# A change to a kernel

A Trainium2 kernel in raw Bass. Each change is traced through the code before it is run; then its result is given, and at the end why.

## The inputs

From the reference program:

~~~python
D_MODEL = 1024
BATCH = 1
SEQ = 256
DEPTH = 1
D_MIX = D_MODEL
HEAD_DIM = 64
D_ATTN = D_MIX // 2
N_Q_HEADS = D_ATTN // HEAD_DIM
N_KV_HEADS = 2
Q_PER_KV = N_Q_HEADS // N_KV_HEADS
WINDOW = 128
BLOCK = WINDOW
D_SSM = D_MIX - D_ATTN
SSM_GROUP = 16
N_SSM_GROUPS = D_SSM // SSM_GROUP
STATE = 64
D_KV = N_KV_HEADS * HEAD_DIM
D_IN = D_ATTN + 2 * D_KV + D_SSM
D_FF = ((8 * D_MODEL // 3 + 127) // 128) * 128
N_MOD = 9
EPS = 1e-6
DEPTH_2 = 2
RMS_EPS = 1e-6
D_FF_2 = 2816
MACARON_WEIGHT = 0.5
N_EVEN = (DEPTH_2 + 1) // 2
N_ODD = DEPTH_2 // 2
POOL_WIDTH = D_MODEL // 2
POOL_GROUPS = 4
POOL_GROUP_DIM = POOL_WIDTH // POOL_GROUPS
POOL_WINDOWS = (2, 4, 8, 16)
HYENA_WIDTH = D_MODEL // 2
HYENA_ORDER = 2
HYENA_SHORT_CONV = 3
HYENA_POS_DIM = 33
HYENA_FILTER_HIDDEN = 64
HYENA_FAST_DECAY_PCT = 0.3
HYENA_SLOW_DECAY_PCT = 1.5
HYENA_DECAY_TARGET = 1e-2
EVEN_IN_WIDTH = POOL_WIDTH + (HYENA_ORDER + 1) * HYENA_WIDTH
EVEN_OUT_WIDTH = POOL_WIDTH + HYENA_WIDTH
def setup_inputs(seed=0):
    out = dict(first_inputs(seed))
    for name, value in second_inputs(seed + 1).items():
        if name != "x":
            out[name + "_2"] = value
    return out
def setup_inputs(seed=0):
    import zlib
    import numpy as np
    out = dict(_drawn_inputs(seed))
    spreads = {}
    factors = {'g_pre_ff1': 3.622,
     'g_post_ff1': 4.798,
     'ssm_a_re': 8.0,
     'ssm_log_step': 2.886,
     'ssm_b_re': 3.159,
     'ssm_b_im': 3.277,
     'ssm_c_re': 3.066,
     'ssm_c_im': 3.217,
     'ssm_b_glu': 8.0,
     'g_attn_out': 2.694,
     'g_ssm_out': 3.086,
     'g_pre_ff2': 3.872,
     'g_post_ff2': 5.959,
     'pool_scale_2': 3.084,
     'mla_q_norm_g_2': 8.0,
     'mla_kv_norm_g_2': 8.0}
    for name, (base, spread) in spreads.items():
        noise = np.random.default_rng([zlib.crc32(name.encode()), seed]).standard_normal(out[name].shape)
        drawn = base * np.exp(spread * noise) if base else spread * noise
        out[name] = __import__('jax').numpy.asarray(drawn.astype(out[name].dtype))
    for name, factor in factors.items():
        out[name] = (out[name] * factor).astype(out[name].dtype)
    return out
~~~

## The kernel

This version passes the check below. Parts that the changes do not touch are left out, as marked.

~~~python
import math
from contextlib import ExitStack
import numpy as np
import concourse.bass as bass
from concourse import mybir
F32 = mybir.dt.float32
F32R = mybir.dt.float32r
I32 = mybir.dt.int32
ALU = mybir.AluOpType
ACT = mybir.ActivationFunctionType
AX = mybir.AxisListType
P = 128
D = 1024
KT = D // P
SEQ = 256
MT = SEQ // P
# ... lines 17 to 20 left out
EPS = 1e-6
HEADS, HD = 8, 64
# ... lines 23 to 29 left out
STAGES = [("ffn", 0), ("mix1", 0), ("ffn", 1), ("ffn", 2), ("mix2", 0), ("ffn", 3),
          ("ffn", 4), ("mix3", 0), ("ffn", 5)]
SIZE = {"ffn": FFN_PANELS, "mix1": MIX1_PANELS, "mix2": MIX2_PANELS, "mix3": MIX3_PANELS}
FIRST = {}
# ... lines 34 to 37 left out
COLS = {}
# ... lines 39 to 53 left out
def build_program(nc, panels, ada, cols, rows, sinks, ssm_mats, tables, pool_mats, rope, near,
                  pool_w, decay, mlp_w, feats, x_in, out, spectrum, last_stage):
    ctx = ExitStack()
    with ctx:
        def sb(name, shape, dt=F32):
            return ctx.enter_context(nc.sbuf_tensor(name, shape, dt))
        def sem(name):
            return ctx.enter_context(nc.semaphore(name))
        X = sb("X", [P, MT, D])
# ... lines 63 to 65 left out
        h_hi = sb("h_hi", [P, KT, SEQ], F32R)
        h_lo = sb("h_lo", [P, KT, SEQ], F32R)
        f_hi = sb("f_hi", [P, 2, SEQ], F32R)
        f_lo = sb("f_lo", [P, 2, SEQ], F32R)
        C = sb("C", [P, N_COLS])
        ident = sb("ident", [P, P])
        ones = sb("ones", [P, P])
        mods = sb("mods", [P, 6, KT])
        pre_scale = sb("pre_scale", [P, 3, KT])
        stat = sb("stat", [P, 64])
        par = sb("par", [P, 20, 16])
        ARENA = 26112
        arena = sb("arena", [P, ARENA])
        def region(at, *shape):
            size = int(np.prod(shape))
            assert at + size <= ARENA, (at, shape)
            v = arena[:, at:at + size]
            if len(shape) == 2:
                return v.rearrange("p (a b) -> p a b", b=shape[1])
# ... lines 85 to 92 stand in the diff
        gate_rows = region(11264, 3, D)
        ssm_raw = region(11264, 4, 256)
        rot_tmp = region(11264, 16, 128)
        b_rows = region(13312, 2, 512)
# ... lines 97 to 99 left out
        ffn_buf = region(25088, 4, SEQ)
        def col(name, i=0, n=1):
            at, _ = COLS[name]
            return C[:, at + i:at + i + n]
        bank = [ctx.enter_context(nc.psum_tensor(f"bank{i}", [P, 512], F32)) for i in range(8)]
# ... lines 105 to 107 left out
        lo_ready = sem("lo_ready")
        panel_used = sem("panel_used")
# ... lines 110 to 113 left out
        class Order:
            def __init__(self, eng, s):
                self.eng, self.s, self.n = eng, s, 0
            def __call__(self, ins):
                self.n += 1
                ins.then_inc(self.s, 1)
                self.eng.wait_ge(self.s, self.n)
        def then(eng, ins, s, value):
            ins.then_inc(s, 1)
            eng.wait_ge(s, value)
        def split_hi(act, g0, i=0):
            slot = g0 % RING
            act.wait_ge(raw_loaded[slot], 16 * (g0 // RING + 1) + 16 * i)
            if g0 >= RING:
                act.wait_ge(panel_used, g0 - (RING - 1) + RING * i)
            act.activation(w_hi[:, slot, :], raw[:, slot, :], ACT.Copy).then_inc(hi_ready, 1)
        def split_lo(dve, g0, i=0):
            slot = g0 % RING
            dve.wait_ge(hi_ready, g0 + 1 + RING * i)
            dve.tensor_tensor(w_lo[:, slot, :], raw[:, slot, :], w_hi[:, slot, :].bitcast(F32),
                              ALU.subtract).then_inc(lo_ready, 1)
# ... lines 135 to 139 left out
                split_lo(dve, g)
        def product3(pe, out_ap, wh, wl, xh, xl, start, stop, weights_move=False):
            last = None
            for n, (w, x) in enumerate(((wh, xh), (wh, xl), (wl, xh))):
# ... lines 144 to 161 stand in the diff
            for m in range(MT):
                t = slice(m * P, (m + 1) * P)
                for n in range(2):
# ... lines 165 to 258 stand in the diff
                token_product(pe, g, f_hi[:, f % 2, :], f_lo[:, f % 2, :], start, stop, i)
            def tiles(lo, hi):
                with pe.Fori(lo, hi) as i:
                    up(2, i)
# ... lines 263 to 273 left out
            else:
                tiles(0, FT // 2 - 1)
            down(FT - 1, stop=True)
        def ffn_act(act, n):
# ... lines 278 to 284 stand in the diff
                               ACT.Copy).then_inc(f_hi_done, 1)
            def tiles(lo, hi):
                with act.Fori(lo, hi) as i:
                    for f in (2, 3):
# ... lines 289 to 305 left out
        def ffn_dve(dve, n):
            base, s0 = FIRST[("ffn", n)], FT * n
            def hidden(f, i=0):
                dve.wait_ge(silu_done, s0 + f + 1 + 2 * i)
# ... lines 310 to 316 stand in the diff
            def tiles(lo, hi, with_ada=False):
                with dve.Fori(lo, hi) as i:
                    for f in (2, 3):
                        for j in range(3):
# ... lines 321 to 334 left out
            for f in (FT - 2, FT - 1):
                dve_panels(dve, base + 3 * f + 2, 3)
                hidden(f)
# ... lines 338 to 376 stand in the diff
        const_ready = sem("const_ready")
        column_sums = sem("column_sums")
        mods_done = sem("mods_done")
# ... lines 380 to 382 left out
        c_act = stat[:, 16:16 + KT]
        def ada_add(dve, chunk, k, i=0):
# ... lines 385 to 388 left out
            src = ada_ring[:, slot, :]
# ... lines 390 to 393 left out
            else:
                dve.tensor_scalar(dst, src, c_act[:, 0:1], None, ALU.mult).then_inc(ada_used, 1)
        def sum_columns(pe, part, at):
            mm = None
            for k in range(KT):
                mm = pe.matmul(bank[7][:, at + k:at + k + 1], part[:, k * P:(k + 1) * P],
# ... lines 400 to 721 left out
        NEGMAX, SUMS, SINK, RDEN = range(4)
# ... lines 723 to 757 left out
        root_done = sem("root_done")
        M1 = FIRST[("mix1", 0)]
        def m1_projection_pe(pe):
# ... lines 761 to 767 stand in the diff
            b = bank[4 + head % 2]
            if head >= 2:
                pe.wait_ge(sc_biased, head - 1)
# ... lines 771 to 773 left out
        def attention_values_pe(pe, head):
# ... lines 775 to 778 left out
            for c in range(3):
                tr = pe.transpose(b[:, c * P:(c + 1) * P], scores[:, head, c * P:(c + 1) * P], ident[:, :])
            tr.then_inc(p_in_psum, 1)
# ... lines 782 to 791 left out
        def input_pe(pe, s):
# ... lines 793 to 795 left out
            for part in range(2):
                mm = pe.matmul(bank[2 + s % 2][:, part * SEQ:(part + 1) * SEQ], b_turned[r, part, q, :],
                               u_t[r, q, :], start=True, stop=True)
            mm.then_inc(bu_done, 1)
        def output_pe(pe, s):
# ... lines 801 to 803 left out
            for n, (part, term) in enumerate(((0, 0), (2, 1), (2, 2), (1, 3))):
                mm = pe.matmul(o, c_rows[:, part, s, :], rot_out[:, s % 2, term, :], start=n == 0,
                               stop=n == 3)
            mm.then_inc(y_done, 1)
        def mix1_pe(pe):
            m1_projection_pe(pe)
            pe.wait_ge(m1_evac, 10)
            for m in range(MT):
                tr = pe.transpose(bank[4][:, m * P:(m + 1) * P], v_t[:, m * P:(m + 1) * P], ident[:, :])
            tr.then_inc(v_turned, 1)
# ... lines 814 to 836 left out
            for n in range(4):
                slot_at = M1 + 10 + n // 2
                pe.wait_ge(lo_ready, slot_at + 1)
                mm = channel_product(pe, bank[2 + n // 2][:, (n % 2) * SEQ:(n % 2 + 1) * SEQ], slot_at,
                                     k_tiles=4, at=(n % 2) * 512, k0=4, used=n % 2 == 1)
# ... lines 842 to 845 left out
            for k in range(KT):
                pe.wait_ge(m_lo, k // 2 + 1)
                token_product(pe, M1 + 12 + k, h_hi[:, k, :], h_lo[:, k, :], k == 0, k == KT - 1)
        def turn_attention_pe(pe):
            pe.wait_ge(attn_scaled, 2)
            for k in range(4):
                for m in range(MT):
                    tr = pe.transpose(bank[4 + k // 2][:, (k % 2) * SEQ + m * P:(k % 2) * SEQ + m * P + P],
                                      attn[:, m, k * P:(k + 1) * P], ident[:, :])
                if k % 2:
                    tr.then_inc(attn_turned, 1)
        def mix1_act(act, order):
# ... lines 858 to 864 stand in the diff
                    ins = act.activation(q_t[:, j - 4, :], src, ACT.Copy, scale=HD ** -0.5)
                else:
                    ins = act.activation(k_t if j == 8 else v_t, src, ACT.Copy)
                ins.then_inc(m1_evac, 1)
            act_panels(act, M1 + 13, 3)
            act.wait_ge(v_turned, 1)
            act.activation(v_tok[:, :, :].rearrange("p m c -> p (m c)"), bank[4][:, 0:SEQ],
                           ACT.Copy).then_inc(v_ready, 1)
            act.wait_ge(sc_max, 3)
            order(act.activation(m1_small[:, SINK, :], m1_small[:, SINK, :], ACT.Exp))
            for head in range(8):
                for b, c in ((0, slice(0, P)), (1, slice(P, 3 * P))):
                    i = 2 * head + b
                    act.activation(scores[:, head, c], scores[:, head, c], ACT.Exp,
                                   bias=m1_small[:, NEGMAX, i:i + 1],
                                   accum_out=m1_small[:, SUMS, i:i + 1]).then_inc(sc_exp, 1)
            for head in range(8):
# ... lines 882 to 884 left out
                act.activation(p_turned[:, head % 2, :], bank[4 + head % 2][:, 0:384],
                               ACT.Copy).then_inc(p_evac, 1)
            for m in range(MT):
                act.wait_ge(attn_done, m + 1)
                act.activation(region(1024 * m, 512), attn[:, m, :], ACT.Square,
                               accum_out=stat[:, 32 + m:33 + m]).then_inc(attn_squares, 1)
            for k in range(4):
                act.wait_ge(attn_turned, k // 2 + 1)
                act.activation(h32[:, k, :], bank[4 + k // 2][:, (k % 2) * SEQ:(k % 2 + 1) * SEQ],
                               ACT.Copy, scale=col("g_attn", k)).then_inc(m_evac, 1)
            for b in range(2):
                act.wait_ge(m_evac, 2 * b + 2)
                act.activation(h_hi[:, 2 * b:2 * b + 2, :], h32[:, 2 * b:2 * b + 2, :],
                               ACT.Copy).then_inc(m_hi, 1)
            for b in range(2):
# ... lines 900 to 902 left out
                act.activation(h_hi[:, 4 + 2 * b:6 + 2 * b, :], y32[:, r, :], ACT.Copy).then_inc(y_hi, 1)
            for n in range(4):
                act.wait_ge(panel_used, M1 + 11 + n // 2)
                act.activation(gate_in[:, n, :], bank[2 + n // 2][:, (n % 2) * SEQ:(n % 2 + 1) * SEQ],
                               ACT.Sigmoid, bias=col("b_glu", n)).then_inc(sig_done, 1)
            act_panels(act, M1 + 16, 2)
            for n in range(4):
# ... lines 910 to 912 left out
                act.activation(y_squares[:, n % 2, :], gate_in[:, n, :], ACT.Square).then_inc(gsq_done, 1)
            act.wait_ge(gsum_done, 4)
            order(act.activation(rms_row, bank[4][:, 0:SEQ], ACT.Copy, scale=1.0 / 512, bias=EPS))
            act.activation(rms_row, rms_row, ACT.Sqrt).then_inc(root_done, 1)
            for b in range(2, 4):
                act.wait_ge(m_evac, 2 * b + 2)
                act.activation(h_hi[:, 2 * b:2 * b + 2, :], h32[:, 2 * b:2 * b + 2, :],
                               ACT.Copy).then_inc(m_hi, 1)
            act_panels(act, M1 + 18, 5)
# ... lines 922 to 928 stand in the diff
                if s >= 2:
                    pool.wait_ge(y_done, s - 1)
                z = rot_in[:, 1, :, :]
# ... lines 932 to 935 left out
                if s == 13:
                    for m in range(MT):
                        pool.wait_ge(attn_squares, m + 1)
                        ss = stat[:, 32 + m:33 + m]
                        order(pool.tensor_scalar(ss, ss, 1.0 / 512, EPS, ALU.mult, ALU.add))
                        pool.tensor_tensor(ss, ss, stat[:, MINUS_HALF:MINUS_HALF + 1],
                                           ALU.pow).then_inc(attn_rstd, 1)
# ... lines 943 to 960 left out
        def mix1_dve(dve, order):
# ... lines 962 to 964 left out
            def bias(head):
# ... lines 966 to 973 left out
            def maxima():
# ... lines 975 to 979 left out
                for b in range(2):
                    dve.tensor_tensor(sx[:, :, b], sink_row, mx[:, :, b], ALU.subtract).then_inc(sc_max, 1)
# ... lines 982 to 1078 left out
        def mix2_loads(pool):
            pool.wait_ge(x_done, 12)
# ... lines 1081 to 1087 left out
        def forward_pe(pe, first_bank, o):
            pe.wait_ge(z_evac, MT * (o + 1))
            for f in range(2):
                for s in range(2):
                    for m in range(MT):
                        mm = pe.matmul(bank[first_bank + 2 * f + s][:, :],
                                       forward[:, s, m, f * P:(f + 1) * P], z_tok[:, m, :],
                                       start=m == 0, stop=m == MT - 1)
                    mm.then_inc(z_spectrum, 1)
        def inverse_pe(pe, o):
            pe.wait_ge(spectra_product, 4 * o + 4)
            for c in range(4):
                for f in range(2):
                    for s in range(2):
                        mm = pe.matmul(bank[6 + c // 2][:, (c % 2) * SEQ:(c % 2 + 1) * SEQ],
                                       product[:, 2 * f + s, c * P:(c + 1) * P], inverse[:, s, f, :],
                                       start=f + s == 0, stop=f + s == 2)
                mm.then_inc(z_back, 1)
        def turn_z_pe(pe, first_bank):
            for m in range(MT):
                for c in range(4):
                    tr = pe.transpose(bank[first_bank + m][:, c * P:(c + 1) * P],
                                      conv[:, c, m * P:(m + 1) * P], ident[:, :])
                tr.then_inc(z_turned, 1)
        def mix2_pe(pe):
            for j in range(4):
                g = M2 + j
# ... lines 1115 to 1120 stand in the diff
                                      h_hi[:, k, t], h_lo[:, k, t], k == 0, k == KT - 1,
                                      weights_move=True)
                mm.then_inc(panel_used, 1)
            def parts(lo, hi):
                for j in range(lo, hi):
                    if j >= 2:
                        pe.wait_ge(conv_done, j - 1)
                    channel_product(pe, bank[4 + j % 2][:, 0:SEQ], M2 + 4 + j)
# ... lines 1129 to 1131 left out
            for g in range(4):
                for m in range(MT):
                    mm = pe.matmul(bank[6 + g // 2][:, (g % 2) * SEQ:(g % 2 + 1) * SEQ],
                                   a_tok[:, m, g * P:(g + 1) * P], averages[:, MT * g + m, :],
                                   start=m == 0, stop=m == MT - 1)
                if g % 2:
                    mm.then_inc(averages_done, 1)
# ... lines 1139 to 1141 left out
            for g in range(4):
                if g % 2 == 0:
                    pe.wait_ge(averages_evac, g // 2 + 1)
                mm = pe.matmul(bank[6 + g // 2][:, (g % 2) * SEQ:(g % 2 + 1) * SEQ], pool_ws[:, g, :],
                               averaged[:, g, :], start=True, stop=True)
                if g % 2:
                    mm.then_inc(grouped_done, 1)
# ... lines 1149 to 1161 left out
        def mix2_act(act, order):
            def centre(j):
                act.wait_ge(panel_used, M2 + 5 + j)
                tile = (j + 8) % 12
                act.activation(conv[:, j, :], bank[4 + j % 2][:, 0:SEQ], ACT.Identity,
                               scale=col("conv_w", 12 + tile),
                               bias=col("conv_b", tile)).then_inc(conv_centre, 1)
            def evac_z(first_bank, n):
                for m in range(MT):
                    act.wait_ge(z_turned, n + m + 1)
                    act.activation(z_tok[:, m, :], bank[first_bank + m][:, :], ACT.Copy).then_inc(z_evac, 1)
            def high(b):
                r = slice(2 * b, 2 * b + 2)
                act.activation(h_hi[:, r, :], h32[:, r, :], ACT.Copy).then_inc(m2_hi, 1)
            act_panels(act, M2 + 3, 4)
            act.wait_ge(panel_used, M2 + 4)
            for m in range(MT):
                act.activation(a_tok[:, m, :], bank[m][:, :], ACT.Copy).then_inc(a_evac, 1)
# ... lines 1180 to 1299 left out
        m3_lo = sem("m3_lo")
        M3 = FIRST[("mix3", 0)]
        def mix3_loads(pool):
            pool.wait_ge(x_done, 20)
# ... lines 1304 to 1310 stand in the diff
                               latent_sq[:, n, :], start=n != 1, stop=n != 0)
            mm.then_inc(latent_sums, 1)
            pe.wait_ge(latent_lo, 1)
            for n in range(8):
                channel_product(pe, bank[4 + n // 2][:, SEQ * (n % 2):SEQ * (n % 2) + SEQ],
                                M3 + 4 + n // 4, k_tiles=2, at=256 * (n % 4), used=n % 4 == 3)
            pe.wait_ge(k_rope_done, 1)
            for n in range(8):
                channel_product(pe, bank[n // 2][:, SEQ * (n % 2):SEQ * (n % 2) + SEQ],
                                M3 + 6 + n // 4, k_tiles=2, at=256 * (n % 4), used=n % 4 == 3)
            for n in range(8):
                if n % 2 == 0:
                    pe.wait_ge(q_evac, n // 2 + 1)
# ... lines 1324 to 1330 stand in the diff
                for m in range(MT):
                    mm = pe.matmul(bank[4 + h % 2][:, SEQ * m:SEQ * m + SEQ],
                                   q_rows[0:QK, h, P * m:P * m + P], k_rows[0:QK, h, :],
                                   start=True, stop=True)
                mm.then_inc(scored, 1)
            def turn(h):
# ... lines 1337 to 1339 left out
                for m in range(MT):
                    for c in range(MT):
                        tr = pe.transpose(bank[6 + h % 2][:, SEQ * c + P * m:SEQ * c + P * m + P],
                                          probs[:, h % 2, SEQ * m + P * c:SEQ * m + P * c + P], ident[:, :])
                tr.then_inc(probs_turned, 1)
            def weigh(h):
                pe.wait_ge(probs_evac, h + 1)
                for m in range(MT):
                    for c in range(MT):
                        mm = pe.matmul(bank[2 * m + h // 8][:, 64 * (h % 8):64 * (h % 8) + 64],
                                       probs_by_key[:, h % 2, SEQ * c + P * m:SEQ * c + P * m + P],
                                       values[:, c, 64 * h:64 * h + 64], start=c == 0, stop=c == 1)
                mm.then_inc(head_done, 1)
# ... lines 1353 to 1364 left out
            for b in range(4):
                pe.wait_ge(divided, 2 + b // 2 * 2)
                for j in range(2):
                    for m in range(MT):
                        tr = pe.transpose(bank[4 + b][:, j * SEQ + m * P:j * SEQ + (m + 1) * P],
                                          attended[:, m, (2 * b + j) * P:(2 * b + j + 1) * P], ident[:, :])
                tr.then_inc(attended_turned, 1)
# ... lines 1372 to 1379 left out
        def mix3_act(act, order):
            act_panels(act, M3 + 3, 3)
            act.wait_ge(panel_used, M3 + 2)
            act.activation(latent_sq[:, 0:2, :].rearrange("p t q -> p (t q)"), bank[0][:, :],
                           ACT.Square).then_inc(latent_squares, 1)
            act.wait_ge(panel_used, M3 + 3)
            act.activation(latent_sq[:, 2, :], bank[1][:, 0:SEQ], ACT.Square).then_inc(latent_squares, 1)
# ... lines 1387 to 1392 left out
            act.activation(h_hi[:, 0:3, :], latent[:, :, :], ACT.Copy).then_inc(latent_hi, 1)
# ... lines 1394 to 1427 left out
        def mix3_dve(dve, order):
# ... lines 1429 to 1447 left out
            dve.tensor_tensor(h_lo[:, 0:3, :], latent[:, :, :], h_hi[:, 0:3, :].bitcast(F32),
                              ALU.subtract).then_inc(latent_lo, 1)
            dve_panels(dve, M3 + 6, 4)
            dve.wait_ge(panel_used, M3 + 8)
# ... lines 1452 to 1462 left out
            dve.wait_ge(panel_used, M3 + 9)
            for b in range(2, 4):
                for odd in range(2):
                    ins = dve.tensor_copy(by_head(k_rows, b, odd), of_bank(b, odd))
                    if odd:
                        ins.then_inc(kv_dve, 1)
                    else:
                        order(ins)
            dve.wait_ge(panel_used, M3 + 10)
# ... lines 1472 to 1502 left out
            for b in range(4):
                dve.wait_ge(m3_hi, b + 1)
                r = slice(2 * b, 2 * b + 2)
                dve.tensor_tensor(h_lo[:, r, :].rearrange("p k t -> p (k t)"), bank[4 + b][:, :],
                                  h_hi[:, r, :].bitcast(F32).rearrange("p k t -> p (k t)"),
                                  ALU.subtract).then_inc(m3_lo, 1)
            dve_panels(dve, M3 + 16, 5)
# ... lines 1510 to 1517 stand in the diff
                slot = g0 % RING
                if g0 >= RING:
                    sp.wait_ge(lo_ready, g0 - (RING - 1) + RING * i)
                sp.dma_start(raw[:, slot, :], panels[g0 + RING * i]).then_inc(raw_loaded[slot], 16)
# ... lines 1522 to 1527 left out
            sp.dma_start(X[:, :, :], x_in.rearrange("(m p) d -> p m d", p=P)).then_inc(x_loaded, 16)
# ... lines 1529 to 1547 left out
        def _(pool):
            order = Order(pool, pool_order)
            pool.memset(ones[:, :], 1.0).then_inc(const_ready, 1)
            pool.memset(stat[:, MINUS_HALF - 1:MINUS_HALF + 1], -0.5).then_inc(const_ready, 1)
# ... lines 1552 to 1556 left out
            for at, (kind, n) in enumerate(stages):
                if kind == "mix1":
                    mix1_pool(pool, order)
                if at < 3:
                    add_pool(pool, at, order)
                norm_pool(pool, at + 1, order)
                if at == 2:
                    mix2_loads(pool)
                if at == 4:
                    mix3_loads(pool)
# ... lines 1567 to 1574 stand in the diff
            order = Order(act, act_order)
            act.dma_start(ident[:, :], tables[0]).then_inc(small_loaded, 16)
            act.dma_start(feat_t, feats).then_inc(spec_loaded, 16)
# ... lines 1578 to 1604 left out
        def _(dve):
            order = Order(dve, dve_order)
            ada_next = iter(range(16))
            def spare():
                a = next(ada_next, None)
                if a is not None:
# ... lines 1611 to 1615 left out
                spare()
            spectrum_dve(dve, order, spare)
            for _ in range(16):
# ... lines 1619 to 1625 stand in the diff
                    if n == 0:
                        ada_rest_dve(dve, order)
                elif kind == "mix1":
                    mix1_dve(dve, order)
                elif kind == "mix2":
# ... lines 1631 to 1646 stand in the diff
            pe.wait_ge(small_loaded, 32)
            spectrum_pe(pe)
            ada_first_pe(pe)
            norm_pe(pe, 0)
            for at, (kind, n) in enumerate(stages):
                if kind == "ffn":
                    ffn_pe(pe, n)
                elif kind == "mix1":
                    mix1_pe(pe)
                elif kind == "mix2":
# ... lines 1657 to 1659 left out
                if at + 1 < len(stages):
                    norm_pe(pe, at + 1)
def stream_of_panels(a):
# ... lines 1663 to 1667 left out
    def ffn(gate, up, down):
        g, u, d = columns(gate), columns(up), down.reshape(FT, P, D)
        order = [g[0], u[0]]
# ... lines 1671 to 1699 left out
    for kind, n in STAGES:
# ... lines 1701 to 1733 left out
        hi = np.clip(t - w // 2 + w, 0, SEQ)
# ... lines 1735 to 1785 left out
    result = run_bass_kernel_spmd(nc, [arrays], core_ids=[0])
    return result.results[0]["out"].reshape(1, SEQ, D)
~~~

## The check

Each version is built for the chip and then run in the instruction-level simulator with its race detector on. The run must end, and the outputs must be finite and agree with the reference within bounds. A version can fail by a data race, a semaphore race, a deadlock, NaN or inf, wrong values, a read of memory that it has not written, or a refusal by the build. The simulator fills memory that was never written with NaN and refuses most reads of bytes that still belong to an earlier tile.

## Change 1, to the kernel above

~~~diff
--- before.py
+++ after.py
@@ -85,8 +85,9 @@
             if len(shape) == 3:
                 return v.rearrange("p (a b c) -> p a b c", b=shape[1], c=shape[2])
             return v
-        xhat = region(0, MT, D)
+        gated_sum = region(0, MT, D)
         h32 = region(2048, KT, SEQ)
+        squares = region(2048, 4, 512)
         acc = region(0, 7, D)
         acc0 = region(4096, 2, D)
         ada_ring = region(7168, ADA_RING, D)
@@ -144,18 +145,20 @@
                 a, b = (x, w) if weights_move else (w, x)
                 last = pe.matmul(out_ap, a, b, start=start and n == 0, stop=stop and n == 2)
             return last
-        def channel_product(pe, out_ap, g0, i=0, k_tiles=KT, at=0, k0=0, used=True):
+        def channel_product(pe, out_ap, g0, i=0, k_tiles=KT, at=0, k0=0, used=True, norm=None):
             slot = g0 % RING
             pe.wait_ge(lo_ready, g0 + 1 + RING * i)
             mm = None
             for k in range(k_tiles):
                 w = slice(at + k * P, at + (k + 1) * P)
+                if norm is not None:
+                    pe.wait_ge(h_lo_done, KT * norm + k + 1)
                 mm = product3(pe, out_ap, w_hi[:, slot, w], w_lo[:, slot, w], h_hi[:, k0 + k, :],
                               h_lo[:, k0 + k, :], k == 0, k == k_tiles - 1)
             if used:
                 mm.then_inc(panel_used, 1)
             return mm
-        def token_product(pe, g0, xh, xl, start, stop, i=0):
+        def token_product(pe, g0, xh, xl, start, stop, i=0, result=True):
             slot = g0 % RING
             pe.wait_ge(lo_ready, g0 + 1 + RING * i)
             mm = None
@@ -165,94 +168,97 @@
                     w = slice(n * 512, (n + 1) * 512)
                     mm = product3(pe, bank[2 * m + n][:, :], w_hi[:, slot, w], w_lo[:, slot, w],
                                   xh[:, t], xl[:, t], start, stop, weights_move=True)
+                    if stop and result and 2 * m + n < 3:
+                        mm.then_inc(result_ready, 1)
             mm.then_inc(panel_used, 1)
+        result_ready = sem("result_ready")
         square_done = sem("square_done")
         rstd_done = sem("rstd_done")
-        xhat_done = sem("xhat_done")
+        diag_done = sem("diag_done")
         turned = sem("turned")
-        evac_act = sem("evac_act")
-        evac_dve = sem("evac_dve")
         h_hi_done = sem("h_hi_done")
         h_lo_done = sem("h_lo_done")
         x_done = sem("x_done")
-        SS, RS = 0, 2
+        SS, RS, RSS, RRS = 0, 4, 6, 10
         MINUS_HALF = 63
+        diag = sb("diag", [P, MT, P])
         def norm_scalars(n):
             if n in (0, 1, 2):
                 return pre_scale[:, n, :], mods[:, 2 * n, :]
             at, _ = COLS["norm_g"]
             return C[:, at + (n - 3) * KT:at + (n - 2) * KT], None
+        def mean_square(act, q, source, at):
+            return act.activation(squares[:, q, :], source, ACT.Square, scale=D ** -0.5,
+                                  accum_out=stat[:, at + q:at + q + 1])
+        def quarter(q):
+            return slice((q % 2) * 512, (q % 2) * 512 + 512)
         def norm_act_squares(act, n):
-            act.wait_ge(x_done, 4 * n) if n else act.wait_ge(x_loaded, 16)
-            for m in range(MT):
-                act.activation(xhat[:, m, :], X[:, m, :], ACT.Square,
-                               accum_out=stat[:, SS + m:SS + m + 1]).then_inc(square_done, 1)
+            if n == 0:
+                act.wait_ge(x_loaded, 16)
+            for q in range(4):
+                if n:
+                    act.wait_ge(x_done, 4 * (n - 1) + q + 1)
+                mean_square(act, q, X[:, q // 2, quarter(q)], SS).then_inc(square_done, 1)
         def norm_act_rest(act, n):
             sc, sh = norm_scalars(n)
-            for b in (0, 2):
-                act.wait_ge(turned, 4 * n + b + 1)
-                for j in range(2):
-                    k = 2 * b + j
-                    ps = bank[4 + b][:, j * SEQ:(j + 1) * SEQ]
-                    act.activation(h32[:, k, :], ps, ACT.Identity, scale=sc[:, k:k + 1],
-                                   bias=0.0 if sh is None else sh[:, k:k + 1]).then_inc(evac_act, 1)
-            for b in range(4):
-                act.wait_ge(*((evac_act, 4 * n + b + 2) if b % 2 == 0 else (evac_dve, 4 * n + b + 1)))
-                act.activation(h_hi[:, 2 * b:2 * b + 2, :], h32[:, 2 * b:2 * b + 2, :],
-                               ACT.Copy).then_inc(h_hi_done, 1)
+            for k in range(KT):
+                if k % 2 == 0:
+                    act.wait_ge(turned, 4 * n + k // 2 + 1)
+                ps = bank[4 + k // 2][:, (k % 2) * SEQ:(k % 2 + 1) * SEQ]
+                act.activation(h_hi[:, k, :], ps, ACT.Identity, scale=sc[:, k:k + 1],
+                               bias=0.0 if sh is None else sh[:, k:k + 1]).then_inc(h_hi_done, 1)
+        def rstd_pool(pool, order, squares_at, rstd_at, m):
+            two = stat[:, squares_at + 2 * m:squares_at + 2 * m + 2]
+            rs = stat[:, rstd_at + m:rstd_at + m + 1]
+            order(pool.tensor_scalar(rs, two[:, 0:1], two[:, 1:2], EPS, ALU.add, ALU.add))
+            return pool.tensor_tensor(rs, rs, stat[:, MINUS_HALF:MINUS_HALF + 1], ALU.pow)
         def norm_pool(pool, n, order):
             for m in range(MT):
-                pool.wait_ge(square_done, 2 * n + m + 1)
-                ss = stat[:, SS + m:SS + m + 1]
-                rs = stat[:, RS + m:RS + m + 1]
-                order(pool.tensor_scalar(rs, ss, 1.0 / D, EPS, ALU.mult, ALU.add))
-                pool.tensor_tensor(rs, rs, stat[:, MINUS_HALF:MINUS_HALF + 1],
-                                   ALU.pow).then_inc(rstd_done, 1)
-        def norm_dve(dve, n):
+                pool.wait_ge(square_done, 4 * n + 2 * m + 2)
+                rstd_pool(pool, order, SS, RS, m).then_inc(rstd_done, 1)
+        def norm_dve(dve, n, order):
             for m in range(MT):
                 dve.wait_ge(rstd_done, 2 * n + m + 1)
-                dve.tensor_scalar(xhat[:, m, :], X[:, m, :], stat[:, RS + m:RS + m + 1], None,
-                                  ALU.mult).then_inc(xhat_done, 1)
+                dve.tensor_scalar(diag[:, m, :], ident[:, :], stat[:, RS + m:RS + m + 1], None,
+                                  ALU.mult).then_inc(diag_done, 1)
             sc, sh = norm_scalars(n)
-            for b in (1, 3):
-                dve.wait_ge(turned, 4 * n + b + 1)
-                for j in range(2):
-                    k = 2 * b + j
-                    ps = bank[4 + b][:, j * SEQ:(j + 1) * SEQ]
+            for b in range(4):
+                dve.wait_ge(h_hi_done, KT * n + 2 * b + 2)
+                for k in (2 * b, 2 * b + 1):
+                    ps = bank[4 + b][:, (k % 2) * SEQ:(k % 2 + 1) * SEQ]
+                    hi = h_hi[:, k, :].bitcast(F32)
                     if sh is None:
-                        ins = dve.tensor_scalar(h32[:, k, :], ps, sc[:, k:k + 1], None, ALU.mult)
+                        ins = dve.scalar_tensor_tensor(out=h_lo[:, k, :], in0=ps, scalar=sc[:, k:k + 1],
+                                                       in1=hi, op0=ALU.mult, op1=ALU.subtract)
                     else:
-                        ins = dve.tensor_scalar(h32[:, k, :], ps, sc[:, k:k + 1], sh[:, k:k + 1],
-                                                ALU.mult, ALU.add)
-                    ins.then_inc(evac_dve, 1)
-            for b in range(4):
-                dve.wait_ge(h_hi_done, 4 * n + b + 1)
-                r = slice(2 * b, 2 * b + 2)
-                dve.tensor_tensor(h_lo[:, r, :], h32[:, r, :], h_hi[:, r, :].bitcast(F32),
-                                  ALU.subtract).then_inc(h_lo_done, 1)
+                        order(dve.tensor_scalar(h32[:, k, :], ps, sc[:, k:k + 1], sh[:, k:k + 1],
+                                                ALU.mult, ALU.add))
+                        ins = dve.tensor_tensor(h_lo[:, k, :], h32[:, k, :], hi, ALU.subtract)
+                    ins.then_inc(h_lo_done, 1)
         def norm_pe(pe, n):
             for m in range(MT):
-                pe.wait_ge(xhat_done, 2 * n + m + 1)
-                for b in range(4):
-                    for j in range(2):
-                        k = 2 * b + j
-                        tr = pe.transpose(bank[4 + b][:, j * SEQ + m * P:j * SEQ + (m + 1) * P],
-                                          xhat[:, m, k * P:(k + 1) * P], ident[:, :])
-                    if m == MT - 1:
-                        tr.then_inc(turned, 1)
-            pe.wait_ge(h_lo_done, 4 * n + 4)
+                pe.wait_ge(diag_done, 2 * n + m + 1)
+                for k in range(KT):
+                    at = (k % 2) * SEQ + m * P
+                    mm = pe.matmul(bank[4 + k // 2][:, at:at + P], X[:, m, k * P:(k + 1) * P],
+                                   diag[:, m, :], start=True, stop=True)
+                    if m == MT - 1 and k % 2:
+                        mm.then_inc(turned, 1)
         silu_done = sem("silu_done")
         hidden_done = sem("hidden_done")
         f_hi_done = sem("f_hi_done")
         f_lo_done = sem("f_lo_done")
+        def up_bank(f):
+            return bank[4 + f % 2 if f else 0]
         def ffn_pe(pe, n):
             base, s0 = FIRST[("ffn", n)], FT * n
             def up(f, i=0):
                 g = base + max(3 * f - 1, 0)
                 if s0 + f >= 2:
                     pe.wait_ge(hidden_done, s0 + f - 1 + 2 * i)
-                channel_product(pe, bank[4 + f % 2][:, 0:SEQ], g, i)
-                channel_product(pe, bank[4 + f % 2][:, SEQ:2 * SEQ], g + 1, i)
+                channel_product(pe, up_bank(f)[:, 0:SEQ], g, i,
+                                norm=STAGES.index(("ffn", n)) if f == 0 else None)
+                channel_product(pe, up_bank(f)[:, SEQ:2 * SEQ], g + 1, i)
             def down(f, i=0, start=False, stop=False):
                 pe.wait_ge(f_lo_done, s0 + f + 1 + 2 * i)
                 g = base + (3 * FT - 1 if stop else 3 * f + 4)
@@ -278,7 +284,7 @@
             base, s0 = FIRST[("ffn", n)], FT * n
             def hidden(f, i=0):
                 act.wait_ge(panel_used, base + (3 * f + 1 if f else 2) + RING * i)
-                act.activation(ffn_buf[:, f % 2, :], bank[4 + f % 2][:, 0:SEQ],
+                act.activation(ffn_buf[:, f % 2, :], up_bank(f)[:, 0:SEQ],
                                ACT.Silu).then_inc(silu_done, 1)
                 act.wait_ge(hidden_done, s0 + f + 1 + 2 * i)
                 act.activation(f_hi[:, f % 2, :], ffn_buf[:, 2 + f % 2, :],
@@ -310,7 +316,7 @@
                 if s0 + f >= 2:
                     dve.wait_ge(f_lo_done, s0 + f - 1 + 2 * i)
                 dve.tensor_tensor(ffn_buf[:, 2 + f % 2, :], ffn_buf[:, f % 2, :],
-                                  bank[4 + f % 2][:, SEQ:2 * SEQ], ALU.mult).then_inc(hidden_done, 1)
+                                  up_bank(f)[:, SEQ:2 * SEQ], ALU.mult).then_inc(hidden_done, 1)
                 dve.wait_ge(f_hi_done, s0 + f + 1 + 2 * i)
                 dve.tensor_tensor(f_lo[:, f % 2, :], ffn_buf[:, 2 + f % 2, :],
                                   f_hi[:, f % 2, :].bitcast(F32), ALU.subtract).then_inc(f_lo_done, 1)
@@ -338,39 +344,43 @@
             dve_panels(dve, base + 3 * FT + 2, 1)
         result_squares = sem("result_squares")
         result_rstd = sem("result_rstd")
-        RSS, RRS = 4, 8
+        times_gate = sem("times_gate")
         def last_panel(kind, n):
             return FIRST[(kind, n)] + SIZE[kind]
-        def add_act(act, kind, n, r):
-            act.wait_ge(panel_used, last_panel(kind, n))
+        def wait_result(eng, at, kind, n, q):
+            if q < 3:
+                eng.wait_ge(result_ready, 3 * at + q + 1)
+            else:
+                eng.wait_ge(panel_used, last_panel(kind, n))
+        def add_act(act, kind, n, at):
             for q in range(4):
-                act.activation(xhat[:, q // 2, (q % 2) * 512:(q % 2) * 512 + 512], bank[q][:, :],
-                               ACT.Square,
-                               accum_out=stat[:, RSS + q:RSS + q + 1]).then_inc(result_squares, 1)
-        def add_pool(pool, r, order):
-            pool.wait_ge(result_squares, 4 * r + 4)
-            order(pool.tensor_tensor(stat[:, RRS:RRS + 2], stat[:, RSS:RSS + 4:2],
-                                     stat[:, RSS + 1:RSS + 4:2], ALU.add))
-            order(pool.tensor_scalar(stat[:, RRS:RRS + 2], stat[:, RRS:RRS + 2], 1.0 / D, EPS,
-                                     ALU.mult, ALU.add))
-            pool.tensor_tensor(stat[:, RRS:RRS + 2], stat[:, RRS:RRS + 2],
-                               stat[:, MINUS_HALF - 1:MINUS_HALF + 1], ALU.pow).then_inc(result_rstd, 1)
-        def add_dve(dve, kind, n, r, order):
-            if r is not None:
-                dve.wait_ge(result_rstd, r + 1)
-            else:
-                dve.wait_ge(panel_used, last_panel(kind, n))
+                wait_result(act, at, kind, n, q)
+                mean_square(act, q, bank[q][:, :], RSS).then_inc(result_squares, 1)
+        def add_pool(pool, at, order):
+            for m in range(MT):
+                pool.wait_ge(result_squares, 4 * at + 2 * m + 2)
+                rstd_pool(pool, order, RSS, RRS, m).then_inc(result_rstd, 1)
+        def add_dve(dve, kind, n, at):
+            if at >= 3:
+                for q in range(4):
+                    wait_result(dve, at, kind, n, q)
+                    x = X[:, q // 2, quarter(q)]
+                    dve.scalar_tensor_tensor(out=x, in0=bank[q][:, :],
+                                             scalar=0.5 if kind == "ffn" else 1.0, in1=x,
+                                             op0=ALU.mult, op1=ALU.add).then_inc(x_done, 1)
+                return
             for q in range(4):
-                m, c = q // 2, slice((q % 2) * 512, (q % 2) * 512 + 512)
-                if r is None:
-                    dve.scalar_tensor_tensor(out=X[:, m, c], in0=bank[q][:, :],
-                                             scalar=0.5 if kind == "ffn" else 1.0, in1=X[:, m, c],
-                                             op0=ALU.mult, op1=ALU.add).then_inc(x_done, 1)
-                    continue
-                order(dve.scalar_tensor_tensor(out=xhat[:, m, c], in0=bank[q][:, :],
-                                               scalar=stat[:, RRS + m:RRS + m + 1],
-                                               in1=gate_rows[:, r, c], op0=ALU.mult, op1=ALU.mult))
-                dve.tensor_tensor(X[:, m, c], X[:, m, c], xhat[:, m, c], ALU.add).then_inc(x_done, 1)
+                dve.wait_ge(result_squares, 4 * at + q + 1)
+                dve.tensor_tensor(gated_sum[:, q // 2, quarter(q)], bank[q][:, :],
+                                  gate_rows[:, at, quarter(q)], ALU.mult).then_inc(times_gate, 1)
+            dve.wait_ge(times_gate, 4 * at + 4)
+            for q in range(4):
+                m = q // 2
+                dve.wait_ge(result_rstd, 2 * at + m + 1)
+                x = X[:, m, quarter(q)]
+                dve.scalar_tensor_tensor(out=x, in0=gated_sum[:, m, quarter(q)],
+                                         scalar=stat[:, RRS + m:RRS + m + 1], in1=x,
+                                         op0=ALU.mult, op1=ALU.add).then_inc(x_done, 1)
         c_ready = sem("c_ready")
         x_loaded = sem("x_loaded")
         small_loaded = sem("small_loaded")
@@ -761,7 +771,7 @@
             for j in range(10):
                 if j >= 2:
                     pe.wait_ge(m1_evac, j - 1)
-                channel_product(pe, bank[4 + j % 2][:, 0:SEQ], M1 + j)
+                channel_product(pe, up_bank(j)[:, 0:SEQ], M1 + j, norm=1 if j == 0 else None)
         def attention_pe(pe, head):
             kv, j = head // 4, head % 4
             r = slice(64 * kv, 64 * kv + 64)
@@ -858,7 +868,7 @@
             for j in range(10):
                 split_hi(act, M1 + 3 + j)
                 act.wait_ge(panel_used, M1 + j + 1)
-                src = bank[4 + j % 2][:, 0:SEQ]
+                src = up_bank(j)[:, 0:SEQ]
                 if j < 4:
                     ins = act.activation(u_t[:, j, :], src, ACT.Copy)
                 elif j < 8:
@@ -922,7 +932,7 @@
         def mix1_pool(pool, order):
             pool.wait_ge(x_done, 4)
             pool.dma_start(sink_row, sinks.partition_broadcast(P)).then_inc(near_loaded, 16)
-            pool.wait_ge(h_lo_done, 4 * 1 + 4)
+            pool.wait_ge(h_lo_done, 2 * KT)
             pool.dma_start(near_sb, near).then_inc(near_loaded, 16)
             for s in range(STATE_TILES):
                 pool.wait_ge(states_done, 2 * s + 2)
@@ -1115,6 +1125,7 @@
                 pe.wait_ge(lo_ready, g + 1)
                 for half in range(2):
                     k, w = 2 * j + half, slice(512 * half, 512 * half + 512)
+                    pe.wait_ge(h_lo_done, KT * 4 + k + 1)
                     for m in range(MT):
                         t = slice(m * P, (m + 1) * P)
                         mm = product3(pe, bank[m][:, :], w_hi[:, g % RING, w], w_lo[:, g % RING, w],
@@ -1304,7 +1315,8 @@
             pool.dma_start(rope_t, rope).then_inc(rope_loaded, 16)
         def mix3_pe(pe):
             for j in range(4):
-                channel_product(pe, bank[(0, 0, 1, 2)[j]][:, SEQ * (j == 1):SEQ * (j == 1) + SEQ], M3 + j)
+                channel_product(pe, bank[(0, 0, 1, 2)[j]][:, SEQ * (j == 1):SEQ * (j == 1) + SEQ],
+                                M3 + j, norm=7 if j == 0 else None)
             for n in range(3):
                 pe.wait_ge(latent_squares, 1 + n // 2)
                 mm = pe.matmul(bank[3][:, SEQ * (n // 2):SEQ * (n // 2) + SEQ], ones[:, :],
@@ -1324,7 +1336,7 @@
                 channel_product(pe, bank[4 + n // 2][:, SEQ * (n % 2):SEQ * (n % 2) + SEQ],
                                 M3 + 8, k_tiles=1, at=P * n, k0=2, used=n == 7)
             pe.wait_ge(q_rope_read, 1)
-            token_product(pe, M3 + 9, h_hi[:, 2, :], h_lo[:, 2, :], True, True)
+            token_product(pe, M3 + 9, h_hi[:, 2, :], h_lo[:, 2, :], True, True, result=False)
             def score(h):
                 if h >= 2:
                     pe.wait_ge(soft_exp, 2 * h - 2)
@@ -1510,8 +1522,10 @@
         stages = STAGES[:last_stage]
         block = ctx.enter_context(nc.Block())
         out_stored = sem("out_stored")
+        final_done = sem("final_done")
         final_loaded = sem("final_loaded")
-        final_row = region(2048, D)
+        final_row = region(13824, D)
+        final = region(0, MT, D)
         @block.sync
         def _(sp):
             def load_panel(g0, i=0):
@@ -1567,8 +1581,8 @@
                 if at + 1 == len(stages):
                     pool.dma_start(final_row[:, :], rows[6:7, :].partition_broadcast(P)).then_inc(final_loaded, 16)
             for m in range(MT):
-                pool.wait_ge(xhat_done, 2 * len(stages) + m + 1)
-                pool.dma_start(out[m * P:(m + 1) * P, :], xhat[:, m, :]).then_inc(out_stored, 16)
+                pool.wait_ge(final_done, m + 1)
+                pool.dma_start(out[m * P:(m + 1) * P, :], final[:, m, :]).then_inc(out_stored, 16)
             pool.wait_ge(out_stored, 32)
         @block.scalar
         def _(act):
@@ -1619,7 +1633,7 @@
                 spare()
             ada_first_dve(dve, order)
             dve_panels(dve, 0, 3)
-            norm_dve(dve, 0)
+            norm_dve(dve, 0, order)
             for at, (kind, n) in enumerate(stages):
                 if kind == "ffn":
                     ffn_dve(dve, n)
@@ -1631,16 +1645,16 @@
                     mix2_dve(dve, order)
                 else:
                     mix3_dve(dve, order)
-                add_dve(dve, kind, n, at if at < 3 else None, order)
+                add_dve(dve, kind, n, at)
                 if at + 1 < len(stages):
-                    norm_dve(dve, at + 1)
+                    norm_dve(dve, at + 1, order)
             dve.wait_ge(final_loaded, 16)
             last = len(stages)
             for m in range(MT):
                 dve.wait_ge(rstd_done, 2 * last + m + 1)
-                dve.scalar_tensor_tensor(out=xhat[:, m, :], in0=X[:, m, :],
+                dve.scalar_tensor_tensor(out=final[:, m, :], in0=X[:, m, :],
                                          scalar=stat[:, RS + m:RS + m + 1], in1=final_row[:, :],
-                                         op0=ALU.mult, op1=ALU.mult).then_inc(xhat_done, 1)
+                                         op0=ALU.mult, op1=ALU.mult).then_inc(final_done, 1)
         @block.tensor
         def _(pe):
             pe.wait_ge(const_ready, 2)
~~~

### Trace

1. Hunks in order.
 - Regions: `xhat` becomes `gated_sum` (0..2048); `squares` is added at 2048..4096, over `h32`.
 - `channel_product` gains a per-k `h_lo_done` wait. `token_product` raises `result_ready` for quarters 0..2.
 - Norm: `diag` (SBUF) is added; squares go by quarter; stat slots become SS 0..3, RS 4..5, RSS 6..9, RRS 10..11; transposes become matmuls of X by `diag` into banks 4..7; ACT writes all of `h_hi`, DVE all of `h_lo`.
 - `up_bank` puts f=0 in bank 0, for FFN and mix1, on PE, ACT and DVE.
 - Residual add: by quarter, with `times_gate`.
 - mix1 pool wait becomes `2 * KT`; mix2 and mix3 get norm waits; one mix3 product gets `result=False`.
 - `final_row` moves to 13824; `final` and `final_done` are added.

2. Space. X 8192, h_hi and h_lo 16384, f_hi and f_lo 4096, ident and ones 1024, mods 192, pre_scale 96, stat 256, par 1280, arena 104448: 135968 bytes. The FFN loop handles two tiles of three panels per `RING*i`, so RING reads as 6. Three rings of 6 x 4096 bytes give 73728, total 209696. With `diag` (2 x 128 x 4 = 1024) it is 210720. The Trainium skill's SBUF page gives about 208 KiB usable, leaving about 2,100 bytes for `C`, or about 525 columns. `N_COLS` is left out; the names visible (norm_g, conv_w, conv_b, b_glu, g_attn) are short vectors. No overflow is shown.

3. Diag arithmetic. `pe.matmul(bank[4 + k // 2][:, at:at + P], X[:, m, k * P:(k + 1) * P], diag[:, m, :])` gives X_slice.T @ diag, the channels by tokens with each token scaled by its rstd. k=0, m=1 writes columns 128..256 of bank 4; k=1, m=1 writes 384..512. Each has start and stop, so a cleared bit cannot disturb a finished neighbour. Both operands are F32 in SBUF.

4. Is `ident` loaded before DVE reads it? The ACT queue loads it, and only PE shows `wait_ge(small_loaded, 32)`. DVE reaches `norm_dve(0)` after `spectrum_dve` and `ada_first_dve`; PE's `spectrum_pe` and `ada_first_pe` follow its wait, and column sums come from PE matmuls into bank 7. The exact DVE wait is left out, so this is ordered if either routine consumes a PE result, as its work suggests.

5. Is X complete when PE reads it? For m=0, `diag_done` 2n+1 follows `rstd_done` 2n+1, which follows `square_done` 4n+2, which follows `x_done` 4(n-1)+2. For m=1 the counts are 2n+2, 4n+4 and 4n. For n=0 ACT waits `x_loaded`. Both halves are covered.

6. Statistics. `scale=D ** -0.5` squared is 1/1024, so two quarter sums plus EPS equal the old expression. `rs` is ordered before `pow`. Counts per norm: square_done 4, rstd_done 2, diag_done 2, turned 4, h_hi_done 8, h_lo_done 8. Slots 10..11 are newly used; `c_act` starts at 16 and attention uses 32..33. Other uses are left out.

7. Banks 4..7 in a norm. `turned` rises at odd k of m=1, when that bank is finished. ACT reads bank 4+b; DVE waits `KT * n + 2 * b + 2`, after both ACT reads of it. ACT has moved on to another bank, so there is no collision. In the biased path `order(...)` separates the `h32` write from its read. In the other, in0 is PSUM and in1 SBUF, one PSUM tensor input, as the skill's PSUM page requires.

8. Can PE start a product over a bank still being read? `bank[4 + f % 2 if f else 0]` parses as `(4 + f % 2) if f else 0`: f=0 gives bank 0, f=1 bank 5, f=2 bank 4. Product 0 waits `h_lo_done` 8·norm+1 through 8·norm+8, so every norm read has ended before f=1 touches bank 5. From norm 1 on, bank 0 was last read in the residual add, before `x_done` and hence `diag_done`. `down(0)` overwrites bank 0 only after `f_lo_done` s0+1, behind both hidden reads. The loops use f=2 and 3, banks 4 and 5 as before; f=20 and 21 likewise.

9. mix1. j=0 bank 0, j=1 bank 5, j=2 bank 4 after `m1_evac` 1, j=3 bank 5 after 2, j=9 bank 5 after 8, which is j=7. ACT uses the same `up_bank(j)`. STAGES puts mix1 at 1, mix2 at 4, mix3 at 7, matching `norm=1`, `KT * 4` and `norm=7`. The pool wait of 16 is the end of norm 1. mix2 waits reach k=7 before `parts` uses banks 4 and 5.

10. `result_ready`. The final FFN down has stop at f=21 only; mix1 has it at k=7; mix3's value product is excluded. That gives 3 per stage, so `3 * at + q + 1` fits; quarter 3 uses `panel_used`. The output products of mix2 and mix3 are left out. PE is the only incrementer, and the skill's TensorE page has matmuls complete in program order. While ACT or DVE reads bank q, PE writes a later bank.

11. Residual add. For at<3, DVE waits `result_squares` 4at+q+1, so ACT has left bank q. `times_gate` 4at+4 precedes reads of `gated_sum`; `result_rstd` 2at+m+1 matches two per stage. For stage 2: 12, 12 and 5..6. Gate times rstd is only regrouped. For at>=3 only DVE reads the banks.

12. Does `squares` overwrite live data at 2048..4096? In mix1 the `h32` readers end with `m_lo`, which PE awaits before the last token product. `near_sb` feeds scores, further upstream. The next norm's squares wait for `x_done`, behind `times_gate` 4at+4 and so behind all four earlier ACT writes. In stage 0 `acc[2:4]` lies there; PE's reads of it are in left-out lines. The old code already wrote 0..2048, also part of `acc`, after the same last panel. In the prologue, squares(0) now needs only `x_loaded` and ACT's place to write 2048; the spectrum's regions and that place are left out. This stays the main unseen exposure.

13. Does moving `final_row` to 13824..14848 hit `gate_rows` (11264..14336)? They are last read at stage 2. The DMA follows `norm_pool(9)`, `square_done` 40. `final` at 0..2048 is written after `rstd_done` 19 and 20, and stores wait `final_done` 1 and 2.

14. Deadlock. The norm matmuls need no panel; ACT and DVE prepare next-stage panels before their norm work (`act_panels(act, M1 + 18, 5)`). PE's per-k waits depend only on its own earlier norm matmuls and those two engines. No cycle appears.

15. Weighing. No printed line yields a fault. The riskiest new access in print is product 0 running during the norm; `up_bank` together with the `h_lo_done` wait closes it. The unseen exposures include the prologue contents of 2048..4096, the DVE path to `ident`, and stat 10..11. The forecast is a pass.

Verdict before the run: it passes the check (chance of passing: 79 in 100).

### Result

The version passed the check.

## Why change 1 passed

A near version failed with a data race:

~~~text
PsumBankConflict: PSUM bank conflict (core 0): DVE READ(bank0) and the earlier PE WRITE(bank0) both use PSUM bank 0, partitions 0-31, and nothing orders them: the earlier instruction is PE instruction #8371 and engine DVE is only synchronized with PE instructions through #8358.
Prior Instruction I-8033 :  PE Matmult wait:S[lo_ready]>=391 out=[dt.float32@bank0_set:[[512, 128], [1, 512]]] in=[dt.float32r@w_hi_set:[[6144, 128], [1, 512]], dt.float32r@h_hi_set+1536:[[2048, 128], [1, 128]]] start_tensor_calc=False stop_tensor_calc=False tile_size=(128, 128) tile_position=(0, 0) 
[cut]
~~~

From that version to this one:

~~~diff
--- before.py
+++ after.py
@@ -159,5 +159,5 @@
                 mm.then_inc(panel_used, 1)
             return mm
-        def token_product(pe, g0, xh, xl, start, stop, i=0):
+        def token_product(pe, g0, xh, xl, start, stop, i=0, result=True):
             slot = g0 % RING
             pe.wait_ge(lo_ready, g0 + 1 + RING * i)
@@ -169,5 +169,5 @@
                     mm = product3(pe, bank[2 * m + n][:, :], w_hi[:, slot, w], w_lo[:, slot, w],
                                   xh[:, t], xl[:, t], start, stop, weights_move=True)
-                    if stop and 2 * m + n < 3:
+                    if stop and result and 2 * m + n < 3:
                         mm.then_inc(result_ready, 1)
             mm.then_inc(panel_used, 1)
@@ -1337,5 +1337,5 @@
                                 M3 + 8, k_tiles=1, at=P * n, k0=2, used=n == 7)
             pe.wait_ge(q_rope_read, 1)
-            token_product(pe, M3 + 9, h_hi[:, 2, :], h_lo[:, 2, :], True, True)
+            token_product(pe, M3 + 9, h_hi[:, 2, :], h_lo[:, 2, :], True, True, result=False)
             def score(h):
                 if h >= 2:
@@ -1525,6 +1525,6 @@
         final_done = sem("final_done")
         final_loaded = sem("final_loaded")
-        final_row = region(4096, D)
-        final = region(5120, MT, D)
+        final_row = region(13824, D)
+        final = region(0, MT, D)
         @block.sync
         def _(sp):
~~~

`result_ready` counts 3 per stage. `wait_result` asks for `3 * at + q + 1`, so stage 7 (mix3) asks for 22, 23 and 24. The easiest place to break this is the product in the middle of mix3, `token_product(pe, M3 + 9, ...)`, called with `True, True`. It has `stop` set but is not the stage's result, and `result=False` together with `if stop and result and 2 * m + n < 3` keeps it from counting.

The near version lacks both. The diff also moves `final_row` and `final`, which lie in SBUF and have no part in a conflict on PSUM bank 0. Its middle product lifts the count from 21 to 24, so the residual add can read banks 0 to 2 while the output product still accumulates. The message fits. The PE write to bank 0 waits `lo_ready>=391` and reads `h_hi_set+1536`, which is k = 6 (6 x 256) of a product over `h_hi`, before the stopping k = 7. DVE was synchronized only through #8358, while the write counts as #8371. The message does not name the stage; mix3's add is the likely reader.

The deciding rule comes from code and message: a count orders a reader only if each earlier increment belongs to the expected set. The skill's PSUM page also makes a TensorE write and a VectorE read in one bank and quadrant at the same time a hardware error. On a chip the near version is not run.

The trace in hindsight. The forecast was right. Step 10 decided it: "mix3's value product is excluded. That gives 3 per stage". Recounted, 21 increments precede mix3 and its waits are 22 to 24, as the trace's formula gives. The closing step ranked product 0 during the norm higher, yet step 10 had already closed the place where the near version broke. Step 4 (the DVE path to `ident`), step 6 (other uses of `stat`), step 10 (the output products of mix2 and mix3, on which the count of 3 per stage depends), step 12 (prologue use of 2048..4096, and the place of `near_sb`) and the `N_COLS` part of step 2 rested on left-out lines. The pass settles them for the build and the simulator.

To carry over. When a shared helper gains a semaphore increment under a flag such as `stop`, list every caller that sets the flag and recount the total each waiter expects, since a product inside a stage can raise the count meant for its result.
